# A change to a kernel

A Trainium2 kernel in raw Bass. Each change is traced through the code before it is run; then its result is given, and at the end why.

## The inputs

From the reference program:

~~~python
D_MODEL = 1024
BATCH = 1
SEQ = 512
DEPTH = 1
DEC_BATCH = 8
DEC_SEQ = 8
PAST_LEN = 4096
PAGE_SIZE = 128
D_MIX = D_MODEL
DN_HEADS = 4
DN_DK = 128
DN_DV = 128
DN_QK = DN_HEADS * DN_DK
DN_V = DN_HEADS * DN_DV
DN_CONV = 4
DN_CHUNK = 64
QKV_DIM = 2 * DN_QK + DN_V
SG_GROUPS = 4
SG_CH = (D_MIX - DN_V) // SG_GROUPS
SG_WIDTH = SG_GROUPS * SG_CH
SG_CHUNK = 128
P_IN = QKV_DIM + DN_V + 2 * DN_HEADS + 2 * SG_WIDTH
MEM_LEN = 256
MEM_HEADS = 4
MEM_HD = D_MODEL // MEM_HEADS
PEER_HEADS = 8
PEER_NKEYS = 128
PEER_NEXP = PEER_NKEYS * PEER_NKEYS
PEER_DKEY = 128
PEER_TOPK = 16
PEER_BLOCK = 128
EPS = 1e-6
kernel_name = 'hymba_deltanet_sgu_peer_step'
F32 = jnp.float32
~~~

The reference program's inputs, by name, type and shape:

~~~text
x_prompt: float32 [1, 512, 1024]
x_sample: float32 [8, 8, 1024]
state_delta: float32 [1, 8, 4, 128, 128]
state_conv: float32 [1, 8, 3, 1536]
cache_mem_k: float32 [1, 8, 256, 4, 256]
cache_mem_v: float32 [1, 8, 256, 4, 256]
mem_prompt: float32 [1, 256, 1024]
w_in: float32 [1, 1024, 3080]
conv_w: float32 [1, 4, 1536]
a_log: float32 [1, 4]
dt_bias: float32 [1, 4]
o_norm_g: float32 [1, 128]
sg_ln_g: float32 [1, 4, 128]
sg_ln_b: float32 [1, 4, 128]
sg_w: float32 [1, 4, 128, 128]
sg_b: float32 [1, 4, 128]
w_out: float32 [1, 1024, 1024]
norm_mix_g: float32 [1, 1024]
norm_mem_g: float32 [1, 1024]
mem_norm_g: float32 [1, 1024]
w_mq: float32 [1, 1024, 1024]
w_mk: float32 [1, 1024, 1024]
w_mv: float32 [1, 1024, 1024]
w_mo: float32 [1, 1024, 1024]
norm_ffn_g: float32 [1, 1024]
peer_wq: float32 [1, 1024, 1024]
peer_keys: float32 [1, 8, 2, 128, 64]
peer_u: float32 [1, 16384, 1024]
peer_v: float32 [1, 16384, 1024]
final_norm_g: float32 [1024]
~~~

## The kernel

This version passes the check below. Parts that the changes do not touch are left out, as marked.

~~~python
from contextlib import ExitStack
import numpy as np
import concourse.bass as bass
from concourse import mybir
F32 = mybir.dt.float32
F32R = mybir.dt.float32r
BF16 = mybir.dt.bfloat16
U32 = mybir.dt.uint32
ALU = mybir.AluOpType
ACT = mybir.ActivationFunctionType
AX = mybir.AxisListType.X
P = 128
D = 1024
KT = D // P
# ... lines 15 to 25 left out
NKEY = 128
# ... lines 27 to 70 left out
class Chain:
    def __init__(self, eng, sem):
        self.eng, self.sem, self.n = eng, sem, 0
# ... lines 74 to 80 left out
def norm_sums(pe, cst, sq, ps, n, squares, sums, bank=0):
# ... lines 82 to 87 left out
def norm_root(act, cst, ps, n, rstd, sums, roots, bank=0):
    act.wait_ge(sums, 1)
    act.activation(rstd[:, 0:n].rearrange("p (a n) -> p a n", a=2), ps[:, bank:bank + 2, 0:n // 2], ACT.Sqrt,
                   bias=cst[:, C_EPS:C_EPS + 1], scale=1.0 / D).then_inc(roots, 1)
# ... lines 92 to 108 left out
class SplitTiles:
    def __init__(self, nc, ctx, sem, name):
        sb = lambda n, s, dt=F32: ctx.enter_context(nc.sbuf_tensor(name + n, s, dt))
        self.raw = sb("w_raw", [P, 3, KT, P])
        self.hi = sb("w_hi", [P, 2, KT, P], F32R)
        self.lo = sb("w_lo", [P, 2, KT, P], F32R)
        self.loaded = [sem(f"{name}w_loaded{i}") for i in range(3)]
        self.high, self.low, self.used = sem(name + "w_high"), sem(name + "w_low"), sem(name + "w_used")
# ... lines 117 to 120 left out
    def split_high(self, act, m):
# ... lines 122 to 124 left out
        act.copy(self.hi[:, m % 2], self.raw[:, m % 3]).then_inc(self.high, 1)
    def split_low(self, pool, m):
        pool.wait_ge(self.high, m + 1)
        if m >= 2:
            pool.wait_ge(self.used, m - 1)
        pool.tensor_tensor(self.lo[:, m % 2], self.raw[:, m % 3], self.hi[:, m % 2].bitcast(F32), ALU.subtract
                           ).then_inc(self.low, 1)
    def products(self, pe, m, ps, slot, xhi, xlo, chunks=WHOLE, parts=None):
        pe.wait_ge(self.low, m + 1)
        for k in range(KT):
            if parts is not None:
                pe.wait_ge(parts, k + 1)
            for n, (w, x) in enumerate(((self.hi, xhi), (self.hi, xlo), (self.lo, xhi))):
# ... lines 138 to 141 left out
def split_input_high(act, x, xhi, ready, high):
    for k in range(KT):
        act.wait_ge(ready, k + 1)
        act.copy(xhi[:, k, :], x[:, k, 0:xhi.shape[2]]).then_inc(high, 1)
def split_input_low(dve, x, xhi, xlo, high, low, k):
    dve.wait_ge(high, k + 1)
    dve.tensor_tensor(xlo[:, k, :], x[:, k, 0:xhi.shape[2]], xhi[:, k, :].bitcast(F32), ALU.subtract
                      ).then_inc(low, 1)
def mixer_inputs(nc, io, sem, hT, cst, gains, rows, ps, cT, zT, vv, gate):
    with ExitStack() as ctx:
        def sb(name, shape, dt=F32):
            return ctx.enter_context(nc.sbuf_tensor("in_" + name, shape, dt))
# ... lines 154 to 168 left out
        high, low = sem("in_high"), sem("in_low")
# ... lines 170 to 189 left out
        block = ctx.enter_context(nc.Block())
# ... lines 191 to 243 left out
        def _(act):
# ... lines 245 to 250 left out
            split_input_high(act, nT, nhi, normed, high)
# ... lines 252 to 258 left out
            for i, (kind, x) in enumerate(ITEMS):
# ... lines 260 to 267 left out
                if kind == "ab":
                    act.copy(gate[:, 0:4, :], ps[:, s, 0:32].rearrange("p (i c) -> p i c", c=8))
                    act.copy(gate[0:NS, 4, :], ps[0:NS, s, 32:40]).then_inc(taken, 1)
# ... lines 271 to 275 left out
                elif kind == "turn":
                    for a, (t0, n) in enumerate(TILES[2 * x:2 * x + 2]):
                        ins = act.copy(vv[0:n, 2 * x + a, :], ps[0:n, s + a, :])
                    ins.then_inc(taken, 1)
                elif x < QKV_TILES:
                    act.wait_ge(edges, x + 1)
                    act.copy(pre[:, x % 2, 3:3 + HALF], ps[:, s, 0:HALF])
                    act.copy(pre[:, x % 2, 3 + HALF:3 + SEQ], ps[:, s + 1, 0:SEQ - HALF])
                    act.copy(pre[:, x % 2, 3 + SEQ:].rearrange("p (b t) -> p b t", t=3 + DS)[:, :, 3:],
# ... lines 285 to 302 left out
        def _(dve):
# ... lines 304 to 312 left out
            norm_scale(dve, chain, gains, G_MIX, hT, NT, rstd[:, 0], nT, roots, normed,
                       lambda k: split_input_low(dve, nT, nhi, nlo, high, low, k))
# ... lines 315 to 348 left out
            chain.after(dve.tensor_tensor(v3, v3, last(st[:, 0, :].unsqueeze(2), P), ALU.subtract))
# ... lines 350 to 366 left out
def mixer_core(nc, io, sem, cst, gains, rows, ps, cT, zT, vv, gate):
    NTILE = len(TILES)
    with ExitStack() as ctx:
        def sb(name, shape, dt=F32):
            return ctx.enter_context(nc.sbuf_tensor("dl_" + name, shape, dt))
# ... lines 372 to 388 left out
        S = sb("S", [P, 2, H, P])
# ... lines 390 to 424 left out
        block = ctx.enter_context(nc.Block())
# ... lines 426 to 638 left out
        def _(act):
            def exps_1(i):
# ... lines 641 to 644 left out
                act.copy(cols[0:n, i, :], ps[0:n, 2, 0:8])
# ... lines 646 to 659 left out
            for j, (l, i) in enumerate(STEPS):
# ... lines 661 to 666 left out
                act.copy(X[0:n, j % 2, :, 0:n], ps[0:n, j % 2, 0:H * n].rearrange("p (h n) -> p h n", h=H)
                         ).then_inc(x_out, 1)
            def take_values(i):
# ... lines 670 to 672 left out
                act.copy(vn[:, i % 2, :, :], ps[:, 1, 0:512].rearrange("p (h v) -> p h v", h=H)).then_inc(vn_ready, 1)
            def take_output(i):
                act.wait_ge(o_mm, i + 1)
                act.copy(cT[:, 8:12, i * P:i * P + P], ps[:, 2, 0:H * P].rearrange("p (h n) -> p h n", h=H)
# ... lines 677 to 698 left out
            act.copy(vns, ps[0:NS, 4, 0:512].rearrange("p (h v) -> p h v", h=H)).then_inc(vns_ready, 1)
# ... lines 700 to 704 left out
            act.copy(cT[:, 8:12, SEQ:NT], ps[:, 5, 0:H * NS].rearrange("p (h n) -> p h n", h=H)).then_inc(os_out, 1)
# ... lines 706 to 716 left out
        def _(dve):
            chain = Chain(dve, dve_seq)
            hn = lambda bank, n, p=P: ps[0:p, bank, 0:H * n].rearrange("p (h n) -> p h n", h=H)
            def decays(i):
                n = TILES[i][1]
                dve.wait_ge(act_a, i + 1)
                for h in range(H):
                    dve.tensor_scalar(dec[i % 2][0:n, h, 0:n], ps[0:n, 7 * (i % 2), h * n:h * n + n],
                                      cols[0:n, i, h:h + 1], 0.0, ALU.subtract, ALU.min)
                dve.tensor_tensor(ecols[0:n, i, 1, :], cols[0:n, i, 4:8], cols[0:n, i, 0:4], ALU.subtract
# ... lines 727 to 764 left out
            for j, (l, i) in enumerate(STEPS):
                n = TILES[i][1]
                if l == 0:
                    dve.wait_ge(x_mm, j + 1)
                    one = over(ident[0:n, 0:n], 1, H)
                    dve.tensor_tensor(Dm[0:n, i, :, 0:n], one, hn(j % 2, n, n), ALU.subtract)
                    dve.tensor_tensor(Em[0:n, i, :, 0:n], one, Mb[0:n, j % 3, :, 0:n], ALU.subtract
# ... lines 772 to 775 left out
                if not final(j):
                    dve.tensor_tensor(Dm[0:n, i, :, 0:n], Dm[0:n, i, :, 0:n], hn(2 + j % 2, n, n), ALU.subtract)
                dve.tensor_tensor(Em[0:n, i, :, 0:n], Em[0:n, i, :, 0:n], hn(4 + j % 2, n, n),
                                  ALU.subtract).then_inc(de_done, 1)
# ... lines 780 to 794 left out
            def remainder(i):
# ... lines 796 to 801 left out
                dve.tensor_tensor(R[:, :, :], bv[:, i], t3, ALU.subtract).then_inc(r_ready, 1)
# ... lines 803 to 818 left out
            def sample_remainder():
# ... lines 820 to 823 left out
                dve.tensor_tensor(Rs, bv[0:NS, 4], t3, ALU.subtract).then_inc(rs_ready, 1)
# ... lines 825 to 878 left out
def mixer_output(nc, io, sem, hT, ps, cT):
    with ExitStack() as ctx:
        ohi = ctx.enter_context(nc.sbuf_tensor("ou_ohi", [P, KT, NT], F32R))
        olo = ctx.enter_context(nc.sbuf_tensor("ou_olo", [P, KT, NT], F32R))
        tiles = SplitTiles(nc, ctx, sem, "ou_")
        high, low, added = sem("ou_high"), sem("ou_low"), sem("ou_added")
        w = io["w_out"].rearrange("(k p) c -> p k c", p=P)
        block = ctx.enter_context(nc.Block())
# ... lines 887 to 895 left out
        def _(act):
            for k in range(KT):
                act.copy(ohi[:, k, :], cT[:, 8 + k, :]).then_inc(high, 1)
# ... lines 899 to 909 left out
        def _(dve):
            for k in range(KT):
                dve.wait_ge(high, k + 1)
                dve.tensor_tensor(olo[:, k, :], cT[:, 8 + k, :], ohi[:, k, :].bitcast(F32), ALU.subtract
# ... lines 914 to 917 left out
def memory_attention(nc, io, sem, hT, cst, gains, ps):
# ... lines 919 to 924 left out
    with ExitStack() as ctx:
        def sb(name, shape, dt=F32):
            return ctx.enter_context(nc.sbuf_tensor("at_" + name, shape, dt))
# ... lines 928 to 932 left out
        mv = sb("mv", [P, 2, D])
# ... lines 934 to 950 left out
        high, low = sem("at_high"), sem("at_low")
# ... lines 952 to 954 left out
        scores, maxed, exped, scaled = sem("at_scores"), sem("at_maxed"), sem("at_exped"), sem("at_scaled")
# ... lines 956 to 960 left out
        block = ctx.enter_context(nc.Block())
# ... lines 962 to 1000 left out
        def _(pe):
# ... lines 1002 to 1028 left out
            def score(i):
# ... lines 1030 to 1032 left out
                if i < LAST:
# ... lines 1034 to 1037 left out
                    mm.then_inc(scores, 1)
# ... lines 1039 to 1058 left out
            def mix(i):
# ... lines 1060 to 1070 left out
                for b in range(NB):
# ... lines 1072 to 1075 left out
                    for h in range(4):
                        for m in range(2):
                            mm = pe.matmul(ps[0:NS, 4 + h // 2, (h % 2) * 256:(h % 2 + 1) * 256],
                                           qm[:, b % 2, 2 * h + m], vc[:, m * D + h * 256:m * D + (h + 1) * 256],
# ... lines 1080 to 1100 left out
        def _(act):
# ... lines 1102 to 1108 left out
            for m in range(QUERY):
                tiles.split_high(act, m + 2)
                act.wait_ge(tiles.used, m + 1)
                if m < MEMORY:
                    dst = mkT if m < KT else mvT
                    act.copy(dst[:, m % KT], ps[:, m % 4, 0:MEM]).then_inc(taken, 1)
                else:
                    act.copy(in2(qT[:, m - MEMORY]), pair(ps, m, NT)).then_inc(taken, 1)
                if m < KT:
                    act.activation(qT[:, m, :], hT[:, m, :], ACT.Square).then_inc(squares, 1)
                elif m < MEMORY:
                    if m == KT:
                        norm_root(act, cst, ps, NT, rstd, sums, roots, 4)
                    elif KT + 2 <= m < KT + 6:
                        for k in range(2 * (m - KT - 2), 2 * (m - KT - 1)):
                            act.wait_ge(normed, k + 1)
                            act.copy(nhi[:, k, :], qT[:, k, :]).then_inc(high, 1)
            def turn_out(i):
# ... lines 1127 to 1130 left out
                act.copy(probT[:, i % 2, :, 0:n].rearrange("p (a j) n -> p a j n", a=2),
                         ps[:, 2:4, :].rearrange("p a (j n) -> p a j n", j=4)[:, :, :, 0:n]).then_inc(turned_out, 1)
            def mix_high(i):
                t0, n = TILES[i]
                bank = 4 if i < LAST else 6
                if i == LAST:
                    act.wait_ge(cache_used, 2 * NB)
                    act.copy(mixed_s.rearrange("p (a n) -> p a n", a=2), ps[0:NS, 4:6, :]).then_inc(sample_out, 1)
                act.wait_ge(mixed, i + 1)
                act.copy(nhi[:, :, t0:t0 + n].rearrange("p (a j) n -> p a j n", a=2),
# ... lines 1141 to 1159 left out
        def _(dve):
# ... lines 1161 to 1170 left out
            for k in range(KT):
                split_input_low(dve, qT, nhi, nlo, high, low, k)
# ... lines 1173 to 1176 left out
            def mix_low(i):
# ... lines 1178 to 1181 left out
                dve.tensor_tensor(view(nlo), ps[:, bank:bank + 2, :].rearrange("p a (j n) -> p a j n", j=4)[:, :, :, 0:n],
                                  view(nhi).bitcast(F32), ALU.subtract).then_inc(mixed_low, 1)
# ... lines 1184 to 1186 left out
            for i in range(len(TILES) + 2):
# ... lines 1188 to 1191 left out
                if i < len(TILES):
                    n = TILES[i][1]
                    s = small[0:n, i % 2]
                    if i < LAST:
                        dve.wait_ge(scores, i + 1)
# ... lines 1197 to 1217 left out
ND = 384
DT = ND // P
G0 = ND
# ... lines 1221 to 1226 left out
class Gather:
    FIXED = 5
    SLOTS = 7
    def __init__(self, nc, ctx, sem, hT):
        sb = lambda n, s, dt=F32: ctx.enter_context(nc.sbuf_tensor("ga_" + n, s, dt))
        self.ring = sb("ring", [P, self.FIXED, 2 * D])
        h_flat = hT[:, :, :].rearrange("p k n -> p (k n)")
        self.slots = [self.ring[:, i] for i in range(self.FIXED)] + \
                     [h_flat[:, i * 2 * D:(i + 1) * 2 * D] for i in range(self.SLOTS - self.FIXED)]
        self.flat = self.ring[:, :, :].rearrange("p a b -> p (a b)")
        self.x = sb("x", [P, 2, D])
        self.idx = sb("idx", [P, NPICK], U32)
        self.gate = sb("gate", [P, NPICK])
        self.dot = sb("dot", [P, NPICK])
        self.act = sb("act", [P, NPICK])
        self.weight = sb("weight", [P, NPICK])
        self.landed = [sem(f"ga_landed{i}") for i in range(self.SLOTS)]
        self.dots, self.gelus, self.weights, self.summed = (sem("ga_dots"), sem("ga_gelus"), sem("ga_weights"),
                                                            sem("ga_summed"))
    def u(self, n):
        return self.slots[n % self.SLOTS][:, 0:D]
    def v(self, n):
        return self.slots[n % self.SLOTS][:, D:2 * D]
# ... lines 1250 to 1277 left out
def peer_scores(nc, io, sem, hT, cst, gains, ps, xhi, xlo, scores, gather):
    CHUNKS = 2 * DT + 3
    with ExitStack() as ctx:
        def sb(name, shape, dt=F32):
            return ctx.enter_context(nc.sbuf_tensor("ps_" + name, shape, dt))
        nT, qT = (gather.flat[:, i * KT * NT:(i + 1) * KT * NT].rearrange("p (k n) -> p k n", k=KT) for i in range(2))
# ... lines 1284 to 1289 left out
        kbd = sb("kbd", [P, PH, 2 * NKEY])
# ... lines 1291 to 1293 left out
        score_mm, score_out, high, dve_seq = (sem("ps_score_mm"), sem("ps_score_out"), sem("ps_high"),
# ... lines 1295 to 1299 left out
        block = ctx.enter_context(nc.Block())
        @block.sync
        def _(sp):
            w = io["peer_wq"].rearrange("(k p) c -> p k c", p=P)
            for m in range(KT):
                tiles.load(sp, m, w[:, :, m * P:(m + 1) * P])
                if m == 3:
                    sp.wait_ge(keys_zero, 1)
                    sp.dma_start(kbd[0:64, :, 0:NKEY], io["keysT"][0:64]).then_inc(keys_loaded, 16)
                    sp.dma_start(kbd[64:P, :, NKEY:2 * NKEY], io["keysT"][64:P]).then_inc(keys_loaded, 16)
# ... lines 1310 to 1318 left out
        def _(pe):
            norm_sums(pe, cst, nT, ps, NT, squares, sums)
            for m in range(KT):
# ... lines 1322 to 1324 left out
                for k in range(KT):
# ... lines 1326 to 1328 left out
                    for n, (w, x, g) in enumerate(((tiles.hi, xhi, ghi), (tiles.hi, xlo, glo), (tiles.lo, xhi, ghi))):
# ... lines 1330 to 1362 left out
        def _(act):
# ... lines 1364 to 1367 left out
            for k in range(KT):
                act.wait_ge(normed, k + 1)
                act.copy(xhi[:, k, :], nT[:, k, 0:ND]).then_inc(high, 1)
                act.copy(ghi[:, k, :], nT[:, k, X0:NT]).then_inc(g_high, 1)
            for m in range(KT):
# ... lines 1373 to 1375 left out
                act.copy(qT[:, m, 0:X0], ps[:, 2 * (m % 4), 0:X0])
                act.copy(qT[:, m, X0:NT], ps[:, 2 * (m % 4) + 1, 0:NG]).then_inc(taken, 1)
            for c in range(CHUNKS):
                act.wait_ge(score_mm, c + 1)
                act.copy(scores[:, 8 * c:8 * c + 8, :].rearrange("p (a x) k -> p a (x k)", a=2),
                         ps[:, 2 * (c % 4):2 * (c % 4) + 2, :]).then_inc(score_out, 1)
        @block.vector
        def _(dve):
            chain = Chain(dve, dve_seq)
            def lows(k):
                dve.wait_ge(high, k + 1)
                dve.tensor_tensor(xlo[:, k, :], nT[:, k, 0:ND], xhi[:, k, :].bitcast(F32), ALU.subtract
                                  ).then_inc(low, 1)
                dve.wait_ge(g_high, k + 1)
                dve.tensor_tensor(glo[:, k, :], nT[:, k, X0:NT], ghi[:, k, :].bitcast(F32), ALU.subtract
                                  ).then_inc(g_low, 1)
            norm_scale(dve, chain, gains, G_FFN, hT, NT, rstd, nT, roots, normed, lows)
            dve.wait_ge(normed, KT)
            dve.tensor_copy(nS[:, :, :].rearrange("p k (a n) -> p k a n", a=2), over(nT[:, :, SEQ:NT], 2, 2)
                            ).then_inc(doubled, 1)
            dve.wait_ge(q_zero, 1)
            dve.wait_ge(taken, KT)
            dve.tensor_copy(qS[:, 0:4, 0:NS], qT[:, 0:4, SEQ:NT])
            dve.tensor_copy(qS[:, 4:8, NS:P], qT[:, 4:8, SEQ:NT]).then_inc(q_doubled, 1)
            for i in range(2):
                dve.wait_ge(turned, i + 1)
                dve.tensor_copy(gather.x[:, i, :], bank_pair(ps, 4 + 2 * i)).then_inc(turned_out, 1)
FIRST_SPREAD = 85
PER_STEP = 3
QUADS = ND // 4
EARLY = 48
LATE = 20
LOOP_PICKS = EARLY + QUADS // PER_STEP + LATE
SLOTS = 72
def pick_step(n):
    if n < EARLY - 2:
        return 20 + 4 * n // 3
    if n < EARLY:
        return FIRST_SPREAD - 1
# ... lines 1415 to 1421 stand in the diff
            return ctx.enter_context(nc.sbuf_tensor("ex_" + name, shape, dt))
        u = sb("u", [P, 3, KT, P])
        uhi = sb("uhi", [P, 3, KT, P], F32R)
        ulo = sb("ulo", [P, 3, KT, P], F32R)
        h = sb("h", [P, 2, 2, ND])
        best = sb("best", [P, 16, TOPK])
        where = sb("where", [P, 16, TOPK], U32)
        lookup = sb("lookup", [P, TOPK, PICKS])
        top = sb("top", [P, PH, TOPK])
        topi = sb("topi", [P, PH, TOPK], U32)
        code = sb("code", [P, 3, PICKS], U32)
        power = sb("power", [P, 2, PICKS], U32)
        wheref = sb("wheref", [P, PH, 2, TOPK])
        picks = sb("picks", [P, DT, 3, PICKS])
        drops = sb("drops", [P, DT * PICKS])
        gpick = sb("gpick", [P, 2, PICKS])
        total = sb("total", [P, 2, DT * PH])
        pickT = sb("pickT", [P, 3, ND])
        idle = sb("idle", [P, 2])
        s_flat = scores[:, :, :].rearrange("p c k -> p (c k)")
        spread = [s_flat[:, i * 32 * P:(i + 1) * 32 * P].rearrange("p (e t) -> p e t", t=32) for i in range(2)]
        l_flat = lookup[:, :, :].rearrange("p a j -> p (a j)")
        cand = l_flat[:, 0:PH * SLOTS].rearrange("p (h c) -> p h c", h=PH)
        quads = [l_flat[:, 0:1024], l_flat[:, 1024:2048], s_flat[:, 64 * P:72 * P]]
# ... lines 1446 to 1452 stand in the diff
        hots, scaled, spread_mm, spread_out = (sem("ex_hots"), sem("ex_scaled"), sem("ex_spread_mm"),
                                               sem("ex_spread_out"))
        spread_stored = [sem(f"ex_spread_stored{i}") for i in range(2)]
        ident = cst[:, C_ID:C_ID + P]
        block = ctx.enter_context(nc.Block())
        @block.sync
        def _(sp):
            for j in range(2):
                sp.dma_start(u[:, j], io["uT"][j]).then_inc(u_loaded[j], 16)
            for j in range(NKEY):
                if j + 2 < NKEY:
                    if j >= 1:
# ... lines 1465 to 1472 stand in the diff
                pool.wait_ge(high, j + 1)
                if j >= 3:
                    pool.wait_ge(products, j - 2)
                pool.tensor_tensor(ulo[:, j % 3], u[:, j % 3], uhi[:, j % 3].bitcast(F32), ALU.subtract
                                   ).then_inc(low, 1)
            at = {}
            for n in range(LOOP_PICKS + 4):
                before = n - gather.SLOTS
                step = 13 if before < 0 else pick_step(min(before + 2, LOOP_PICKS - 1)) + 1
                at.setdefault(min(step, NKEY), []).append(n)
            rest(0)
            rest(1)
            for j in range(NKEY + 1):
                if j + 2 < NKEY:
                    rest(j + 2)
                for n in at.get(j, []):
                    if n == 0:
                        pool.wait_ge(chosen, 1)
                    elif n == PICKS:
                        pool.wait_ge(chosen, 2)
                    gather.fetch(pool, io, n)
        @block.scalar
        def _(act):
            def first(j):
                act.wait_ge(u_loaded[j % 3], 16 * (j // 3 + 1))
                if j >= 3:
                    act.wait_ge(products, j - 2)
                act.copy(uhi[:, j % 3], u[:, j % 3]).then_inc(high, 1)
            def scale(q):
                act.wait_ge(hots, q + 1)
                for t in range(4):
                    ins = act.activation(hot[q % 3][:, 1, t], hot[q % 3][:, 1, t], ACT.Copy,
                                         scale=pickT[:, 2, 4 * q + t:4 * q + t + 1])
                ins.then_inc(scaled, 1)
            def evict(q):
                g = q // NG_QUADS
# ... lines 1509 to 1512 left out
                act.copy(spread[g % 2][:, :, c:c + 4], ps[:, 2 + q % 2, :].rearrange("p (t e) -> p e t", t=4)
# ... lines 1514 to 1517 left out
            first(0)
            first(1)
            for j in range(NKEY + 1):
                if j >= 1:
                    act.wait_ge(products, j)
                    c = (j - 1) // 2 % 2
                    if (j - 1) % 2 == 0 and j - 1 >= 4:
                        act.wait_ge(h_stored[c], 16 * ((j - 1) // 4))
                    act.activation(h[:, c, (j - 1) % 2], ps[:, (j - 1) % 2, 0:ND], ACT.Gelu_apprx_tanh
                                   ).then_inc(gelus, 1)
                if j + 2 < NKEY:
                    first(j + 2)
                if j % 2 == 0 and j:
                    act.wait_ge(gelus, j)
                    c = (j // 2 - 1) % 2
                    act.dma_start(io["acts"][(j - 2) // 4, :, 2 * c:2 * c + 2, :], h[:, c]).then_inc(h_stored[c], 16)
                if j == pick_step(0) - 1:
                    act.wait_ge(dropped, 1)
                    act.activation(gather.gate[:, :], gather.gate[:, :], ACT.Exp).then_inc(exps, 1)
# ... lines 1537 to 1542 left out
                for x in range(PER_STEP):
# ... lines 1544 to 1548 left out
                    if q > 0 and q % NG_QUADS == 0 and q <= QUADS:
                        g = q // NG_QUADS - 1
                        act.wait_ge(spread_out, q)
                        act.dma_start(io["gates"][g], spread[g % 2]).then_inc(spread_stored[g % 2], 16)
                for n in at.get(j, []):
                    gather.weigh(act, n)
        @block.tensor
        def _(pe):
# ... lines 1557 to 1564 left out
            for j in range(NKEY):
                if j == FIRST_SPREAD:
                    pe.wait_ge(gated, 2)
                    for t in range(DT):
# ... lines 1569 to 1573 left out
                    pe.wait_ge(turned_out, DT)
# ... lines 1575 to 1577 left out
                for k in range(KT):
                    for n, (w, x) in enumerate(((uhi, xhi), (uhi, xlo), (ulo, xhi))):
                        mm = pe.matmul(ps[:, j % 2, 0:ND], w[:, j % 3, k, :], x[:, k, :],
# ... lines 1581 to 1587 left out
        def _(dve):
# ... lines 1589 to 1600 left out
            def pick(n):
                gather.product(dve, n, x3)
                if n >= 2:
                    gather.add(dve, n - 2, acc)
            def select(row, nh, drop, out, between):
                s = scores[:, row:row + 2 * nh, :]
# ... lines 1607 to 1650 left out
                dve.tensor_tensor(drop, top[:, 0:nh, :], last(top[:, 0:nh, 0:1], TOPK), ALU.subtract)
                flat = topi[:, 0:nh, :].rearrange("p h a -> p (h a)")
                c3, p2 = code[:, :, 0:nj], power[:, :, 0:nj]
                dve.tensor_scalar(c3[:, 0], flat, TOPK - 1, TOPK, ALU.bitwise_and, ALU.bitwise_or)
                after(dve.tensor_scalar(c3[:, 1], flat, 4, None, ALU.logical_shift_right))
# ... lines 1656 to 1675 left out
            def list_rows(c0, n):
                dve.scalar_tensor_tensor(out=gather.idx[:, c0:c0 + n], in0=gpick[:, 0, 0:n], scalar=float(NKEY),
                                         in1=gpick[:, 1, 0:n], op0=ALU.mult, op1=ALU.add).then_inc(chosen, 1)
            select(16 * DT, PH, heads(gather.gate[:, 0:PICKS]), gpick, nothing)
            list_rows(0, PICKS)
            dve.wait_ge(chosen, 1)
            select(16 * DT + 16, PH // 2, heads(gather.gate[:, PICKS:NPICK]), gpick, nothing)
# ... lines 1683 to 1688 left out
                dve.tensor_tensor(out, d, last(total[:, 1, 0:nh].unsqueeze(2), TOPK), ALU.mult).then_inc(gated, 1)
            def between(t, i):
                if t == 0 and i == 0:
                    g = heads(gather.gate[:, :])
                    norm_gates(g, NPICK // TOPK, g, 1)
                if t < DT - 1 or i < 7:
                    for x in range(2):
                        pick(16 * t + 2 * i + x)
            for t in range(DT):
                select(16 * t, PH, heads(drops[:, t * PICKS:(t + 1) * PICKS]), picks[:, t], lambda i: between(t, i))
            dve.tensor_copy(idle[:, 0:1], idle[:, 1:2]).then_inc(dropped, 1)
            dve.wait_ge(exps, 2)
            d3 = heads(drops[:, :])
            after(dve.tensor_reduce(total[:, 0, :], d3, AX, ALU.add))
            after(dve.reciprocal(total[:, 1, :], total[:, 0, :]))
            dve.tensor_tensor(picks[:, :, 2, :].rearrange("p i (h a) -> p i h a", a=TOPK),
                              d3.rearrange("p (i h) a -> p i h a", h=PH),
                              last(total[:, 1, :].rearrange("p (i h) -> p i h", h=PH).unsqueeze(3), TOPK),
                              ALU.mult).then_inc(gated, 1)
            for n in range(EARLY - 2, EARLY):
                pick(n)
            for t in range(DT):
                dve.wait_ge(turned, t + 1)
                dve.tensor_copy(pickT[:, :, t * P:(t + 1) * P],
                                ps[:, 2 + t % 2, 0:3 * P].rearrange("p (q t) -> p q t", q=3)).then_inc(turned_out, 1)
            dve.wait_ge(turned_out, DT)
            for q in range(QUADS):
                if q >= 3:
                    dve.wait_ge(spread_mm, q - 2)
                dve.tensor_tensor(hot[q % 3][:, 0], over(iota, 1, 4), last(pickT[:, 0, 4 * q:4 * q + 4].unsqueeze(2), P),
                                  ALU.is_equal)
                dve.tensor_tensor(hot[q % 3][:, 1], over(iota, 1, 4), last(pickT[:, 1, 4 * q:4 * q + 4].unsqueeze(2), P),
                                  ALU.is_equal).then_inc(hots, 1)
                if q % PER_STEP == PER_STEP - 1:
                    pick(EARLY + q // PER_STEP)
            for n in range(LOOP_PICKS - LATE, LOOP_PICKS):
# ... lines 1725 to 1751 stand in the diff
        products, whole = sem("po_products"), sem("po_whole")
        squares, roots, inverse, normed, stored = (sem("po_squares"), sem("po_roots"), sem("po_inverse"),
                                                   sem("po_normed"), sem("po_stored"))
# ... lines 1755 to 1761 stand in the diff
            pick_of[4 * (n // 3) + n % 3] = LOOP_PICKS + n
# ... lines 1763 to 1769 stand in the diff
        def _(sp):
# ... lines 1771 to 1786 stand in the diff
            for e in range(NKEY):
                if e % 2 == 0 and e + 4 < NKEY:
                    load_v(e + 4)
                if e % 4 == 0 and e // 4 + 2 < GROUPS:
                    load_w(e // 4 + 2)
            for i in range(5):
                t0, n = ORDER[i] * P, size_of(i)
                sp.wait_ge(normed, i + 1)
                sp.dma_start(io["y"][t0:t0 + n, :], out_of(i)[0:n, :]).then_inc(stored, 16)
# ... lines 1796 to 1801 stand in the diff
            n = size_of(i)
            if i == 0:
                act.wait_ge(gather.summed, PICKS)
            else:
                act.wait_ge(whole, i)
            act.activation(out_of(i)[0:n, :], src_of(i)[0:n, :], ACT.Square,
                           accum_out=stat[0:n, 0, i:i + 1]).then_inc(squares, 1)
            act.wait_ge(squares, i + 1)
            act.activation(stat[0:n, 1, i:i + 1], stat[0:n, 0, i:i + 1], ACT.Sqrt, bias=cst[0:n, C_EPS:C_EPS + 1],
# ... lines 1811 to 1833 stand in the diff
                    gather.weigh(act, pick_of[e - 1])
                if e == DONE3 + 2:
                    root(act, 0)
            for i in range(1, 5):
                root(act, i)
        @block.tensor
        def _(pe):
            for e in range(NKEY):
                s = e // 4 % 2
                pe.wait_ge(v_low, e + 1)
                pe.wait_ge(w_low, e // 4 + 1)
                for t in range(DT):
                    for n, (x, y) in enumerate(((whi, vhi), (whi, vlo), (wlo, vhi))):
                        for a in range(2):
                            mm = pe.matmul(ps[:, 2 * t + a, :], x[:, s, e % 4, t * P:(t + 1) * P],
                                           y[:, e % 4, a * 512:(a + 1) * 512], start=(e == 0 and n == 0),
                                           stop=(e == NKEY - 1 and n == 2), skip_group_check=True)
                    if e == NKEY - 1:
                        mm.then_inc(whole, 1)
                if e < NKEY - 1:
                    mm.then_inc(products, 1)
                if e == ADD_H:
                    pe.wait_ge(h_loaded, 32)
                    for t in range(DT):
                        for k in range(KT):
                            pe.matmul(ps[:, 2 * t + k // 4, (k % 4) * P:(k % 4 + 1) * P], hC[:, k, t * P:(t + 1) * P],
                                      ident, start=False, stop=False, skip_group_check=True)
            pe.wait_ge(gather.summed, NPICK)
            pe.wait_ge(normed, 1)
            for a in range(2):
                pe.matmul(ps[0:NS, 6 + a, :], cst[:, C_FOLD:C_FOLD + NS], acc_s[:, a * 512:(a + 1) * 512],
                          start=True, stop=False, skip_group_check=True)
                for k in range(4):
                    mm = pe.matmul(ps[0:NS, 6 + a, k * P:(k + 1) * P], hC[:, 4 * a + k, ND:HC], ident,
                                   start=False, stop=True, skip_group_check=True)
            mm.then_inc(whole, 1)
        @block.vector
        def _(dve):
            def weigh(q):
                s = q % 2
                dve.wait_ge(hg_loaded[s], 16 * (q // 2 + 1))
                dve.wait_ge(gg_loaded[s], 16 * (q // 2 + 1))
                x = w[:, s].rearrange("p b (k t) -> p b k t", t=32)
                dve.tensor_tensor(x, x, g_sb[:, s].rearrange("p k b t -> p b k t"), ALU.mult).then_inc(weighted, 1)
            def rest_w(q):
                dve.wait_ge(w_high, q + 1)
                dve.tensor_tensor(wlo[:, q % 2], w[:, q % 2], whi[:, q % 2].bitcast(F32), ALU.subtract
# ... lines 1881 to 1887 stand in the diff
            def scale(i):
                n = size_of(i)
                dve.wait_ge(roots, i + 1)
                dve.reciprocal(stat[0:n, 2, i:i + 1], stat[0:n, 1, i:i + 1]).then_inc(inverse, 1)
                dve.wait_ge(inverse, i + 1)
                dve.scalar_tensor_tensor(out=out_of(i)[0:n, :], in0=src_of(i)[0:n, :], scalar=stat[0:n, 2, i:i + 1],
                                         in1=gain[0:n, :], op0=ALU.mult, op1=ALU.mult).then_inc(normed, 1)
            weigh(0)
            rest(0)
            rest_w(0)
            rest(1)
            rest(2)
            for e in range(NKEY):
                if e % 4 == 0 and e // 4 + 1 < GROUPS:
                    weigh(e // 4 + 1)
                if e + 3 < NKEY:
                    rest(e + 3)
                if e % 4 == 2 and e // 4 + 1 < GROUPS:
                    rest_w(e // 4 + 1)
                n = pick_of[e]
                if n is not None:
                    gather.product(dve, n, gather.x[:, 0 if n < PICKS else 1, :])
                    if n >= LOOP_PICKS + 2:
                        gather.add(dve, n - 2, target(n - 2))
                if e == DONE3 + 4:
                    dve.wait_ge(gain_loaded, 16)
                    scale(0)
            for n in range(NPICK - 2, NPICK):
                gather.add(dve, n, target(n))
            for i in range(1, 5):
                scale(i)
def build(nc, io):
    with ExitStack() as ctx:
        def sb(name, shape, dt=F32):
            return ctx.enter_context(nc.sbuf_tensor(name, shape, dt))
        held = []
        def sem(name):
            held.append(nc.alloc_semaphore(name=name))
            return held[-1]
        def free_semaphores():
            nc.clear_and_free_semaphores(list(held))
            held.clear()
            nc.all_engine_barrier()
        ps = ctx.enter_context(nc.psum_tensor("ps", [P, 8, 512], F32))
        hT = sb("hT", [P, KT, NT])
        cst = sb("cst", [P, C_N])
        gains = sb("gains", [P, G_N])
        with ExitStack() as mixer:
            rows = mixer.enter_context(nc.sbuf_tensor("rows", [P, R_N], F32))
            cT = mixer.enter_context(nc.sbuf_tensor("cT", [P, 16, NT], F32))
            zT = mixer.enter_context(nc.sbuf_tensor("zT", [P, H, NT], F32))
            vv = mixer.enter_context(nc.sbuf_tensor("vv", [P, 5, 512], F32))
            gate = mixer.enter_context(nc.sbuf_tensor("gate", [P, 5, 8], F32))
            mixer_inputs(nc, io, sem, hT, cst, gains, rows, ps, cT, zT, vv, gate)
            mixer_core(nc, io, sem, cst, gains, rows, ps, cT, zT, vv, gate)
            mixer_output(nc, io, sem, hT, ps, cT)
        free_semaphores()
        memory_attention(nc, io, sem, hT, cst, gains, ps)
# ... lines 1946 to 1958 stand in the diff
def token_major(a):
    return np.ascontiguousarray(a.transpose(2, 1, 0).reshape(a.shape[2], -1))
def layouts(x):
    g = lambda a: np.asarray(a).reshape(-1, P).T
    return {
        "xT": feature_major(np.concatenate([np.asarray(x["x_prompt"]).reshape(SEQ, D),
                                            np.asarray(x["x_sample"]).reshape(NS, D)])),
        "consts": constant_table(),
        "gains": np.ascontiguousarray(np.concatenate(
            [g(x[k]) for k in ("norm_mix_g", "norm_mem_g", "mem_norm_g", "norm_ffn_g", "final_norm_g", "o_norm_g")], 1)),
        "rows": np.concatenate([np.asarray(x[k]).reshape(-1) for k in
                                ("a_log", "dt_bias", "sg_ln_g", "sg_ln_b", "sg_b")]),
        "w_in": np.asarray(x["w_in"])[0],
        "w_out": np.asarray(x["w_out"])[0],
        "conv_w": np.ascontiguousarray(np.asarray(x["conv_w"])[0].T.reshape(QKV_TILES, P, CONV).transpose(1, 0, 2)),
        "state_conv": np.ascontiguousarray(np.asarray(x["state_conv"])[0].transpose(2, 0, 1)
                                           .reshape(QKV_TILES, P, NB, 3).transpose(1, 0, 2, 3)),
        "sg_wT": np.ascontiguousarray(np.asarray(x["sg_w"])[0].transpose(0, 2, 1)),
        "state_delta": np.asarray(x["state_delta"])[0],
        "memT": feature_major(np.asarray(x["mem_prompt"])[0]),
        **{k: np.asarray(x[k])[0] for k in ("w_mq", "w_mk", "w_mv", "w_mo")},
        "cacheT": np.ascontiguousarray(np.asarray(x["cache_mem_k"])[0].reshape(NB, MEM, KT, P).transpose(0, 3, 2, 1)),
        "cache_v": np.ascontiguousarray(np.asarray(x["cache_mem_v"])[0].reshape(NB, 2, P, D).transpose(0, 2, 1, 3)),
        "peer_wq": np.asarray(x["peer_wq"])[0],
        "keysT": np.ascontiguousarray(np.asarray(x["peer_keys"])[0].transpose(1, 3, 0, 2).reshape(P, PH, NKEY)),
        "uT": np.ascontiguousarray(np.asarray(x["peer_u"])[0].reshape(NKEY, NKEY, KT, P).transpose(1, 3, 2, 0)),
        "peer_v": np.asarray(x["peer_v"])[0],
        "uv": np.concatenate([np.asarray(x["peer_u"])[0], np.asarray(x["peer_v"])[0]], 1),
        "final_g": np.asarray(x["final_norm_g"]),
    }
OUTPUTS = {
    "y": (NT, D), "delta_prompt": (P, H, P), "conv_prompt": (P, QKV_TILES, 3), "mem_k": (P, KT, MEM),
    "mem_v": (P, 2, D), "delta_sample": (P, H, NB, P), "conv_sample": (P, QKV_TILES, NB, 3), "vrows": (NS, 512),
}
def make(nc, x):
    arrays = layouts(x)
    io = {n: nc.dram_tensor("in_" + n, list(a.shape), F32, kind="ExternalInput").ap() for n, a in arrays.items()}
    io |= {n: nc.dram_tensor("out_" + n, list(s), F32, kind="ExternalOutput").ap() for n, s in OUTPUTS.items()}
    io["acts"] = nc.dram_tensor("acts", [NKEY // 4, P, 4, ND], F32, kind="Internal").ap()
    io["gates"] = nc.dram_tensor("gates", [ND // 32, P, P, 32], F32, kind="Internal").ap()
# ... lines 1999 to 2001 left out
def kernel(**inputs):
# ... lines 2003 to 2010 left out
    return (
        y[:SEQ].reshape(1, SEQ, D),
        y[SEQ:].reshape(NB, DS, D),
# ... lines 2014 to 2021 left out
~~~

## The check

Each version is built for the chip and then run in the instruction-level simulator with its race detector on. The run must end, and the outputs must be finite and agree with the reference within bounds. A version can fail by a data race, a semaphore race, a deadlock, NaN or inf, wrong values, a read of memory that it has not written, or a refusal by the build. The simulator fills memory that was never written with NaN and refuses most reads of bytes that still belong to an earlier tile.

## Change 1, to the kernel above

~~~diff
--- before.py
+++ after.py
@@ -1415,7 +1415,24 @@
     if n < LOOP_PICKS - LATE:
         return FIRST_SPREAD + n - EARLY
     return FIRST_SPREAD + QUADS // PER_STEP + (n - LOOP_PICKS + LATE) // 2
-def peer_experts(nc, io, sem, cst, ps, xhi, xlo, scores, gather):
+class Firsts:
+    def __init__(self, sem, scores):
+        flat = scores[:, :, :].rearrange("p c k -> p (c k)")
+        self.w = flat[:, 0:8 * ND].rearrange("p (s b t) -> p s b t", s=2, b=4)
+        self.g = flat[:, 8 * ND:16 * ND].rearrange("p (s k b t) -> p s k b t", s=2, k=ND // 32, b=4)
+        self.v = flat[:, 16 * ND:16 * ND + 2 * D].rearrange("p (e d) -> p e d", e=2)
+        self.w_loaded = [sem(f"po_w_loaded{i}") for i in range(2)]
+        self.g_loaded = [sem(f"po_g_loaded{i}") for i in range(2)]
+        self.v_loaded = [sem(f"po_v_loaded{i}") for i in range(2)]
+        self.h_stored = [sem(f"ex_h_stored{i}") for i in range(2)]
+    def load_w(self, sp, io, q):
+        for c in range(2):
+            sp.wait_ge(self.h_stored[c], 16 * (q + 1))
+        sp.dma_start(self.w[:, q % 2], io["acts"][q]).then_inc(self.w_loaded[q % 2], 16)
+    def load_g(self, sp, io, q):
+        sp.dma_start(self.g[:, q % 2], io["gates"].rearrange("k p e t -> p k e t")[:, :, 4 * q:4 * q + 4, :]
+                     ).then_inc(self.g_loaded[q % 2], 16)
+def peer_experts(nc, io, sem, cst, ps, xhi, xlo, scores, gather, output):
     NG_QUADS = 8
     with ExitStack() as ctx:
         def sb(name, shape, dt=F32):
@@ -1446,7 +1463,7 @@
         hot = [x.rearrange("p (i t k) -> p i t k", i=2, t=4) for x in quads]
         u_loaded = [sem(f"ex_u_loaded{i}") for i in range(3)]
         high, low, products, gelus = sem("ex_high"), sem("ex_low"), sem("ex_products"), sem("ex_gelus")
-        h_stored = [sem(f"ex_h_stored{i}") for i in range(2)]
+        h_stored = output.h_stored
         seq, chosen, dropped, exps, gated = (sem("ex_seq"), sem("ex_chosen"), sem("ex_dropped"), sem("ex_exps"),
                                              sem("ex_gated"))
         turned, turned_out = sem("ex_turned"), sem("ex_turned_out")
@@ -1465,8 +1482,11 @@
                         sp.wait_ge(low, j)
                     sp.dma_start(u[:, (j + 2) % 3], io["uT"][j + 2]).then_inc(u_loaded[(j + 2) % 3], 16)
             for c in range(2):
-                sp.wait_ge(h_stored[c], 16 * (NKEY // 4))
                 sp.wait_ge(spread_stored[c], 16 * (ND // 64))
+            output.load_w(sp, io, 0)
+            output.load_g(sp, io, 0)
+            sp.dma_start(output.v[:, :, :], io["peer_v"].rearrange("(p e) d -> p e d", p=P)[:, 0:2, :]
+                         ).then_inc(output.v_loaded[0], 16)
         @block.gpsimd
         def _(pool):
             def rest(j):
@@ -1725,27 +1745,26 @@
                 pick(n)
             for n in range(LOOP_PICKS - 2, LOOP_PICKS):
                 gather.add(dve, n, acc)
-def peer_output(nc, io, sem, cst, ps, gather):
+def peer_output(nc, io, sem, cst, ps, scores, gather, first):
     GROUPS = NKEY // 4
     HC = ND + NS
     with ExitStack() as ctx:
         def sb(name, shape, dt=F32):
             return ctx.enter_context(nc.sbuf_tensor("po_" + name, shape, dt))
-        v = sb("v", [P, 4, D])
+        v_late = sb("v", [P, 2, D])
+        v_pairs = [first.v, v_late]
+        v = lambda e: v_pairs[e // 2 % 2][:, e % 2]
         vhi = sb("vhi", [P, 4, D], F32R)
         vlo = sb("vlo", [P, 4, D], F32R)
-        w = sb("w", [P, 2, 4, ND])
-        g_sb = sb("g", [P, 2, ND // 32, 4, 32])
+        w, g_sb = first.w, first.g
         whi = sb("whi", [P, 2, 4, ND], F32R)
+        hC = sb("hC", [P, KT, HC])
         wlo = sb("wlo", [P, 2, 4, ND], F32R)
         acc_s = sb("acc_s", [P, D])
-        hC = sb("hC", [P, KT, HC])
         gain = sb("gain", [P, D])
         y3 = sb("y3", [P, D])
         stat = sb("stat", [P, 3, 5])
-        v_loaded = [sem(f"po_v_loaded{i}") for i in range(2)]
-        hg_loaded = [sem(f"po_hg_loaded{i}") for i in range(2)]
-        gg_loaded = [sem(f"po_gg_loaded{i}") for i in range(2)]
+        v_loaded, hg_loaded, gg_loaded = first.v_loaded, first.w_loaded, first.g_loaded
         h_loaded, gain_loaded = sem("po_h_loaded"), sem("po_gain_loaded")
         v_high, v_low, weighted, w_high, w_low = (sem("po_v_high"), sem("po_v_low"), sem("po_weighted"),
                                                   sem("po_w_high"), sem("po_w_low"))
@@ -1755,7 +1774,6 @@
         ident = cst[:, C_ID:C_ID + P]
         block = ctx.enter_context(nc.Block())
         v_dram = io["peer_v"].rearrange("(p e) d -> p e d", p=P)
-        g_dram = io["gates"].rearrange("k p e t -> p k e t")
         TAIL = NPICK - LOOP_PICKS
         pick_of = [None] * NKEY
         for n in range(TAIL):
@@ -1763,7 +1781,7 @@
         ADD_H = 16
         DONE3 = next(e for e in range(NKEY) if pick_of[e] == PICKS + 2) + 2
         ORDER = [3, 0, 1, 2, 4]
-        out_of = lambda i: y3[:, :] if i == 0 else v[:, i - 1, :]
+        out_of = lambda i: y3[:, :] if i == 0 else v(i - 1)
         src_of = lambda i: bank_pair(ps, 2 * ORDER[i] if ORDER[i] < 3 else 6)
         size_of = lambda i: NS if i == 4 else P
         @block.sync
@@ -1771,16 +1789,16 @@
             def load_v(m):
                 if m >= 4:
                     sp.wait_ge(v_low, m - 2)
-                sp.dma_start(v[:, m % 4:m % 4 + 2], v_dram[:, m:m + 2, :]).then_inc(v_loaded[m // 2 % 2], 16)
+                sp.dma_start(v_pairs[m // 2 % 2][:, :, :], v_dram[:, m:m + 2, :]).then_inc(v_loaded[m // 2 % 2], 16)
             def load_w(q):
                 if q >= 2:
                     sp.wait_ge(w_low, q - 1)
-                sp.dma_start(w[:, q % 2], io["acts"][q]).then_inc(hg_loaded[q % 2], 16)
-                sp.dma_start(g_sb[:, q % 2], g_dram[:, :, 4 * q:4 * q + 4, :]).then_inc(gg_loaded[q % 2], 16)
-            load_w(0)
-            load_v(0)
+                first.load_w(sp, io, q)
+                first.load_g(sp, io, q)
             load_v(2)
             load_w(1)
+            for c in range(2):
+                sp.wait_ge(first.h_stored[c], 16 * (NKEY // 4))
             sp.dma_start(hC[:, :, 0:ND], io["saved"][:, :, 0:ND]).then_inc(h_loaded, 16)
             sp.dma_start(hC[:, :, ND:HC], io["saved"][:, :, SEQ:NT]).then_inc(h_loaded, 16)
             sp.dma_start(gain[:, :], io["final_g"].partition_broadcast(P)).then_inc(gain_loaded, 16)
@@ -1796,6 +1814,7 @@
             sp.wait_ge(stored, 16 * 5)
         @block.gpsimd
         def _(pool):
+            pool.wait_ge(v_high, 1)
             for n in range(LOOP_PICKS + 4, NPICK):
                 gather.fetch(pool, io, n)
         def root(act, i):
@@ -1811,23 +1830,23 @@
                            scale=1.0 / D).then_inc(roots, 1)
         @block.scalar
         def _(act):
-            def first(e):
+            def high(e):
                 act.wait_ge(v_loaded[e // 2 % 2], 16 * (e // 4 + 1))
                 if e >= 4:
                     act.wait_ge(products, e - 3)
-                act.copy(vhi[:, e % 4], v[:, e % 4]).then_inc(v_high, 1)
+                act.copy(vhi[:, e % 4], v(e)).then_inc(v_high, 1)
             def first_w(q):
                 act.wait_ge(weighted, q + 1)
                 if q >= 2:
                     act.wait_ge(products, 4 * q - 4)
                 act.copy(whi[:, q % 2], w[:, q % 2]).then_inc(w_high, 1)
-            first(0)
+            high(0)
             first_w(0)
-            first(1)
-            first(2)
+            high(1)
+            high(2)
             for e in range(NKEY):
                 if e + 3 < NKEY:
-                    first(e + 3)
+                    high(e + 3)
                 if e % 4 == 1 and e // 4 + 1 < GROUPS:
                     first_w(e // 4 + 1)
                 if e and pick_of[e - 1] is not None:
@@ -1881,7 +1900,7 @@
                                   ).then_inc(w_low, 1)
             def rest(e):
                 dve.wait_ge(v_high, e + 1)
-                dve.tensor_tensor(vlo[:, e % 4], v[:, e % 4], vhi[:, e % 4].bitcast(F32), ALU.subtract
+                dve.tensor_tensor(vlo[:, e % 4], v(e), vhi[:, e % 4].bitcast(F32), ALU.subtract
                                   ).then_inc(v_low, 1)
             def target(n):
                 return bank_pair(ps, 6) if n < PICKS else acc_s[:, :]
@@ -1946,13 +1965,14 @@
         free_semaphores()
         with ExitStack() as peer:
             gather = Gather(nc, peer, sem, hT)
+            scores = peer.enter_context(nc.sbuf_tensor("scores", [P, 16 * DT + 24, NKEY], F32))
             with ExitStack() as dense:
                 xhi = dense.enter_context(nc.sbuf_tensor("xhi", [P, KT, ND], F32R))
                 xlo = dense.enter_context(nc.sbuf_tensor("xlo", [P, KT, ND], F32R))
-                scores = dense.enter_context(nc.sbuf_tensor("scores", [P, 16 * DT + 24, NKEY], F32))
+                first = Firsts(sem, scores)
                 peer_scores(nc, io, sem, hT, cst, gains, ps, xhi, xlo, scores, gather)
-                peer_experts(nc, io, sem, cst, ps, xhi, xlo, scores, gather)
-            peer_output(nc, io, sem, cst, ps, gather)
+                peer_experts(nc, io, sem, cst, ps, xhi, xlo, scores, gather, first)
+            peer_output(nc, io, sem, cst, ps, scores, gather, first)
 def feature_major(a):
     a = np.asarray(a)
     return np.ascontiguousarray(a.T.reshape(-1, P, a.shape[0]).transpose(1, 0, 2))
~~~

### Trace

1. Hunks in order.
 - `Firsts` is new: `w`, `g` and `v` are views of `scores`. It owns `po_w_loaded`, `po_g_loaded`, `po_v_loaded` and `ex_h_stored`, two semaphores each. `load_w` waits on `h_stored`.
 - `peer_experts` takes `output` and uses `output.h_stored`.
 - Its SP tail drops the wait `h_stored[c] >= 16 * (NKEY // 4)`, keeps the `spread_stored` waits, then issues loads of `w`, `g` and `v`.
 - `peer_output`: `v` shrinks to `v_late` [P,2,D] plus `first.v`; `w` and `g_sb` become views; `hC` moves between `whi` and `wlo`; three semaphore pairs come from `first`; `g_dram` goes.
 - `out_of`, `load_v` and the SP `load_w` are rewritten; the full `h_stored` wait now stands before the `hC` loads.
 - Pool gains `wait_ge(v_high, 1)`; act's `first(e)` is renamed `high(e)`; `rest` uses `v(e)`.
 - `build` allocates `scores` before `xhi`/`xlo`, outside `dense`.

2. Shapes of the views. `scores` has 16*3+24 = 72 rows of 128, or 9216 floats. `w` takes [0, 3072) = 2*4*384. `g` takes [3072, 6144) = 2*12*4*32. `v` takes [6144, 8192) = 2*1024. All lie below 8192, the start of `quads[2]` (`s_flat[:, 64 * P:72 * P]`). The three views are disjoint and their element counts match the DMA sources: `io["acts"][q]` is [P,4,384], the gates slice is [P,12,4,32], and the `peer_v` slice is [P,2,1024].

3. Does the early load overwrite `spread` while it is still being stored? `spread[0]` is [0, 4096) and `spread[1]` is [4096, 8192). Stores of `io["gates"][g]` run for g = 0..11, six on each parity. SP still waits for `spread_stored[c]` to reach 16*(384//64) = 96 on both, so every store has read its source and written DRAM. A DMA's semaphore at its full count means that the data has landed, as the Trainium skill's DMA page states. The evictions that wrote `spread` precede those stores (`act.wait_ge(spread_out, q)`). DVE's `select` reads of `scores` precede its `hots`, on which spreading depends. The same wait covers the DRAM reads of `gates`, here and in every later `load_g`, since those follow on SP.

4. Does `load_w` read `acts[q]` before it is written? At j=2 act stores `acts[0,:,0:2]` with c=0; at j=4, `acts[0,:,2:4]` with c=1. At j=6, c=0 goes to `acts[1]`; at j=126 and j=128, `acts[31]` gets c=0 and c=1. So q needs 16*(q+1) on both, which is what `load_w` waits for: 16 for q=0, 32 for q=1, 512 for q=31.
 Can two stores on one semaphore mix their counts? Before `h[:, 0]` is rewritten at j=5, act waits `h_stored[0] >= 16*(4//4) = 16`; the next store on it is at j=6. One store per semaphore is in flight, so the threshold names whole stores.

5. The removed wait guarded the `h` buffer too. When `peer_experts` exits, the last stores (j=126, 128) may still be reading `h`, whose SBUF is then released. Which `peer_output` buffer lands there? Offsets from the end of `scores`, in allocation order:
 - experts: `xhi` 0–12288, `xlo` –24576, `u` –36864, `uhi` –49152, `ulo` –61440, `h` 61440–67584 (2*2*384*4 = 6144).
 - output: `v_late` 0–8192, `vhi` –24576, `vlo` –40960, `whi` –53248, `hC` 53248–67584 (8*448*4 = 14336), `wlo` 67584–79872.
 `h` therefore lies wholly inside `hC`, and `wlo` begins exactly at its end. This takes contiguous allocation in order; every size is a multiple of 1024, so padding does not shift it. `hC` is written only by the two SP loads from `saved`, both after `sp.wait_ge(first.h_stored[c], 16 * (NKEY // 4))` = 512 for c=0 and c=1. Each c receives 32 stores, so 512 is reachable and means that all reads of `h` are over. PE reads `hC` after `h_loaded >= 32`, or later still.

6. Do other new buffers meet old users? `v_late`, `vhi`, `vlo` and `whi` cover `xhi`, `xlo`, `u`, `uhi` and part of `ulo`, all used by compute engines or by loads already consumed. They rest on the join at the end of the experts Block, as the earlier `v` at that base did; the Block's internals are not printed. The only DMAs left running across it are the `h` stores and the three new loads (destinations inside `scores`, still allocated).

7. `v` slots. `v(e)` is `v_pairs[e // 2 % 2][:, e % 2]`: e=0,1 in `first.v`, 2,3 in `v_late`, 4,5 in `first.v` again. The experts SP gives `v_loaded[0]` its first 16; `load_v(2)` gives `v_loaded[1]` its first; `load_v(4)` brings `v_loaded[0]` to 32. `high(4)` waits 16*(4//4+1) = 32. Overwriting pair 0 at m=4 needs `v_low >= 2`, after `rest(0)` and `rest(1)`, which follow act's copies through `v_high`. At the end m=126 fills pair 1, and `high(127)` waits 16*32 = 512 on `v_loaded[1]`: 32 loads. The count holds.

8. `w`/`g` slots. Slot 0 gets q=0 in experts, slot 1 gets `load_w(1)`. `load_w(2)` waits `w_low >= 1`, after `rest_w(0)`, the last read of `w[:, 0]`; act's `whi` copy precedes it via `w_high`. `g[:, 0]` was read earlier by `weigh(0)`. `weigh(q)` waits 16*(q//2+1) on each semaphore, matching one load per visit.

9. Could the new Pool wait deadlock? `v_high` becomes 1 from `high(0)`, which needs only `v_loaded[0] >= 16`, issued before the block. DVE's opening `weigh(0)`, `rest(0)`, `rest_w(0)`, `rest(1)` and `rest(2)` need SP and act, not Pool. No cycle forms. `gather.fetch` is left out, but the addition only delays it.

10. Final outputs: `out_of(1..4)` are `v(0)..v(3)`. `root(act, 1)` waits `whole >= 1`, set after the e=127 products, which needed `v_low >= 128`; all `v` reads and loads are finished. The four rows are distinct.

11. Names and space. No `first(e)` call remains in `peer_output`'s act code, and `first` there is the parameter; `peer_experts` keeps its own local `first`. Excluding `cst` and `gains`, experts needs 18432+52992+36864+24576+69832 = 202696 bytes per partition, unchanged by moving `scores`. Output needs 18432+52992+36864+92220 = 200508, less than experts, which already fits. The number of semaphores is unchanged.

12. Weighing. No fault was found. The riskiest new access is the `hC` load over `h` while the last `acts` stores may be in flight; the moved `sp.wait_ge(first.h_stored[c], 16 * (NKEY // 4))` closes it, provided that allocation follows the order of step 5. The early loads into `scores` are closed by the kept `spread_stored` waits. The forecast is a pass, with the residual risk being a race on `h` if the layout differs.

Verdict before the run: it passes the check (chance of passing: 88 in 100).

### Result

The version passed the check. It also gave the right result on a Trainium2 chip.

## Why change 1 passed

A near version failed with a data race:

~~~text
RaceCondition: Single-core race (core 0)
WRITE(po_wlo) without proper synchronization with prior op READ(ex_h) that updates ex_h_stored0 to 512, but this WRITE only waited on ex_h_stored0 >= 496 since its last clear or decrement (20 increments before that are not counted). The prior op is SDMA packets on HWDGE queue of Activation (qActDynamicHW) engines 0,1,2,3,4,5,6,7,8,9,10,11,12,13,14,15 (#74 on engine 0).
[cut]
~~~

From that version to this one:

~~~diff
--- before.py
+++ after.py
@@ -1759,7 +1759,7 @@
         w, g_sb = first.w, first.g
         whi = sb("whi", [P, 2, 4, ND], F32R)
+        hC = sb("hC", [P, KT, HC])
         wlo = sb("wlo", [P, 2, 4, ND], F32R)
         acc_s = sb("acc_s", [P, D])
-        hC = sb("hC", [P, KT, HC])
         gain = sb("gain", [P, D])
         y3 = sb("y3", [P, D])
@@ -1798,4 +1798,6 @@
             load_v(2)
             load_w(1)
+            for c in range(2):
+                sp.wait_ge(first.h_stored[c], 16 * (NKEY // 4))
             sp.dma_start(hC[:, :, 0:ND], io["saved"][:, :, 0:ND]).then_inc(h_loaded, 16)
             sp.dma_start(hC[:, :, ND:HC], io["saved"][:, :, SEQ:NT]).then_inc(h_loaded, 16)
~~~

Experts' SP tail no longer waits for the full count of `h_stored` (its `output.load_w(sp, io, 0)` waits for only 16 on each), so the last `acts` stores, issued by act at j=126 and j=128, can still be reading `h` when `peer_output` reuses those bytes.

With allocation in declaration order, counted from the end of `scores`, `h` is bytes 61440–67584. In this version `hC` is 53248–67584 and `wlo` begins at 67584, so only `hC` covers `h`. Both `hC` loads are issued by SP after `sp.wait_ge(first.h_stored[c], 16 * (NKEY // 4))`, that is 512 on each semaphore. A DMA's completion count at its full value means its data has landed (the Trainium skill's DMA page), so the source has been read.

In the near version `wlo` came directly after `whi`, at 53248–65536, and overlapped `h`. It is written by DVE in `rest_w`, which waits on no `h_stored`. The message says exactly this: WRITE(po_wlo) against READ(ex_h), which brings `ex_h_stored0` to 512, with only 496 waited for. The 496 matches act's wait before it rewrites `h` at j=125: 16 * (124 // 4). Moving `hC` puts the SP-loaded buffer over `h`, and the added wait orders it. In the kernel before the change, the experts' SP tail held the full wait.

The rule comes from the code and the message.

The trace in hindsight. Step 5 decided it: it placed `h` wholly inside `hC`, with `wlo` starting at the end, and found the 512 wait ahead of both `hC` loads. The recounted values agree: 96 on each `spread_stored`, 512 on `h_stored` and `v_loaded[1]`, 69832 and 92220 bytes, totals 202696 and 200508. Step 5 assumed contiguous allocation in declaration order; the near version's clash of `po_wlo` with `ex_h` fits that layout, and with the pass it answers the layout doubt left in step 12. Step 6 rested on the Block's join, whose internals are not printed, and step 9 on `gather.fetch`, which is left out; the pass shows no fault there.

To carry over. When a change drops an end-of-phase DMA wait, find which later buffer takes over that DMA's source bytes, and check that the engine writing it first waits for the full completion count. Reordering allocations changes which buffer that is.
